# A change to a kernel

A Trainium2 kernel in raw Bass. Each change is traced through the code before it is run; then its result is given, and at the end why.

## The inputs

From the reference program:

~~~python
D_MODEL = 1024
BATCH = 1
SEQ = 256
DEPTH = 2
CTX_LEN = 256
GRID_W = 64
N_MOD = 6
RMS_EPS = 1e-6
NEG_INF = -1e30
D_POOL = D_MODEL // 2
POOL_WINDOWS = (2, 4, 8, 16)
D_POOL_GROUP = D_POOL // len(POOL_WINDOWS)
NA_HEAD_DIM = 64
D_NA = D_MODEL - D_POOL
NA_HEADS = D_NA // NA_HEAD_DIM
WIN_R = 8
WIN_C = 16
D_IN_EVEN = D_POOL + 3 * D_NA
RW_HEAD = 64
RW_HEADS = D_MODEL // RW_HEAD
DECAY_LORA = 64
AAA_LORA = 64
GATE_LORA = 128
GN_EPS = 64e-5
D_FF = 4 * D_MODEL
HEAD_DIM = 64
ROPE_DIM = HEAD_DIM // 4
ROPE_THETA = 500000.0
NORM_EPS = 1e-6
NEG_INF_2 = -1e30
FORCE_SCORE = 1e6
MOBA_HEADS = D_MODEL // (2 * HEAD_DIM)
MOBA_BLOCK = 256
MOBA_TOPK = 3
MOBA_QCHUNK = 32
DIFF_HEADS = D_MODEL // (4 * HEAD_DIM)
DIFF_VDIM = 2 * HEAD_DIM
DIFF_QCHUNK = 128
MOBA_W = MOBA_HEADS * HEAD_DIM
DIFF_QK_W = DIFF_HEADS * 2 * HEAD_DIM
DIFF_V_W = DIFF_HEADS * DIFF_VDIM
EVEN_IN = 3 * MOBA_W + 2 * DIFF_QK_W + DIFF_V_W
EVEN_MIX = MOBA_W + DIFF_V_W
NSA_GROUP = 4
CMP_BLOCK = 32
def setup_inputs(seed=0):
    out = dict(first_inputs(seed))
    for name, value in second_inputs(seed + 1).items():
        if name != "x":
            out[name + "_2"] = value
    return out
def setup_inputs(seed=0):
    import zlib
    import numpy as np
    out = dict(_drawn_inputs(seed))
    spreads = {}
    factors = {'ev_rpb': 8.0,
     'rw_w1': 8.0,
     'rw_w2': 8.0,
     'rw_a0': 3.521,
     'rw_a1': 4.479,
     'rw_a2': 4.112,
     'rw_kk': 3.099,
     'rw_lnb': 8.0,
     'norm1_g_2': 8.0,
     'norm2_g_2': 4.039,
     'final_g_2': 2.894,
     'ev_lambda_2': 8.0,
     'ev_subln_g_2': 8.0,
     'od_cmp_pos_2': 6.59,
     'od_cmp_b1_2': 8.0,
     'od_cmp_b2_2': 8.0,
     'moe_bg_2': 8.0,
     'moe_be_2': 8.0}
    for name, (base, spread) in spreads.items():
        noise = np.random.default_rng([zlib.crc32(name.encode()), seed]).standard_normal(out[name].shape)
        drawn = base * np.exp(spread * noise) if base else spread * noise
        out[name] = jnp.asarray(drawn.astype(out[name].dtype))
    for name, factor in factors.items():
        out[name] = (out[name] * factor).astype(out[name].dtype)
    return out
~~~

## The kernel

This version passes the check below. Parts that the changes do not touch are left out, as marked.

~~~python
import numpy as np
import concourse.bass as bass
from concourse import mybir
from contextlib import ExitStack
FP32 = mybir.dt.float32
FP32R = mybir.dt.float32r
INT32 = mybir.dt.int32
ALU = mybir.AluOpType
ACT = mybir.ActivationFunctionType
AX = mybir.AxisListType
P = 128
D = 1024
KT = D // P
SEQ = 256
CTX, X = 0, 1
# ... lines 16 to 22 left out
PAIRS = KT
# ... lines 24 to 30 left out
CONST_COLS = {}
def _const(name, width, _at=[0]):
# ... lines 33 to 88 left out
PARAM_COLS = {}
def _param(name, width, _at=[0]):
# ... lines 91 to 99 left out
def columns(v):
    v = np.asarray(v)
    return v.reshape(-1, P).T
# ... lines 103 to 128 left out
def weight_blocks(a):
# ... lines 130 to 153 left out
    for layer in range(2):
        blocks = []
        for e in range(N_EXPERTS):
            both = np.concatenate([np.asarray(a["moe_w_gate_2"][layer, e]), np.asarray(a["moe_w_up_2"][layer, e])], 1)
# ... lines 158 to 160 left out
    taken = dict.fromkeys(g, 0)
# ... lines 162 to 188 left out
def small_weights(a):
    tall = lambda w: np.asarray(w).reshape(KT, P, P).transpose(1, 0, 2).reshape(P, D)
    pair = lambda w: tall(np.concatenate([np.asarray(w)[0, 0], np.asarray(w)[0, 1]], 1))
    stack = lambda w: np.asarray(w)[0].reshape(P, D)
    pool = np.asarray(a["ev_pool_w"])[0].transpose(1, 0, 2).reshape(P, 512)
    return np.ascontiguousarray(np.concatenate(
        [pair(a["rw_w1"]), pair(a["rw_a1"]), tall(a["rw_g1"]), stack(a["rw_w2"]), stack(a["rw_a2"]),
# ... lines 196 to 231 left out
        self.taken = {}
# ... lines 233 to 236 left out
    def step(self, *event, by=1, sem=None):
        s = sem or self.counter
        self.count[s] = self.count.get(s, 0) + by
        self.own = (s, self.count[s])
        if event:
            self.mark(*event)
        return self.semaphore(s), by
    def mark(self, *event):
        assert event not in self.events.at, event
        self.events.at[event] = self.own
    def wait_ge(self, name, value):
        if name is not None and self.reached.get(name, 0) < value:
            self.reached[name] = value
            self.eng.wait_ge(self.semaphore(name), value)
def bass_two_blocks(nc, weights, consts, params, small, bias, pool_inv, x_t, out_t, events):
    ctx = ExitStack()
    with ctx:
# ... lines 254 to 258 left out
        def after(*event):
            if not events.known:
                return None, 0
            return events.known[event]
        sb = lambda name, width: ctx.enter_context(nc.sbuf_tensor(name, [P, width], FP32))
# ... lines 264 to 271 left out
        def cn(name, a=0, w=None, rows=slice(0, P)):
            at, width = CONST_COLS[name]
            return CN[rows, at + a:at + (a + w if w else width)]
        def pr(name, a=0, w=None, rows=slice(0, P)):
            at, width = PARAM_COLS[name]
            return PR[rows, at + a:at + (a + w if w else width)]
# ... lines 278 to 285 left out
        def psum(bank, a=0, w=512, rows=slice(0, P)):
            return ps[rows, bank, a:a + w]
        XT = area(0, 2, KT, SEQ)
        HT = area(4096, 2, KT, SEQ)
        YT = area(8192, 2, KT, SEQ)
        SQ = area(12288, 2, KT, SEQ)
        RS = area(16384, 2, SEQ)
        FREE = 16896
        SMALL = ARENA - 6144
        ARENA_AT = nc.sbuf_base - 4 * ARENA
        def rounded(name, at, *dims):
            n = int(np.prod(dims))
            assert at + n <= ARENA, (name, at, dims)
            t = nc.alloc_sbuf_tensor_at(name, [P, n], FP32R, offset=ARENA_AT + 4 * at)
            if len(dims) == 1:
                return t[:, :]
            names = "abcd"[:len(dims)]
            return t[:, :].rearrange(f"p ({' '.join(names)}) -> p {' '.join(names)}", **dict(zip(names, dims)))
# ... lines 304 to 340 left out
        def slot(j, k, width, a=0, w=None, rows=slice(0, P)):
            at = (j % N_SLOTS) * SLOT + k * width + a
            return ring[rows, at:at + (w or width)]
        bank_state = {"next": 0, "holder": [None] * 8, "open": list(range(7))}
        def take_bank(pe, key, banks=None):
# ... lines 346 to 353 left out
        def bank_of(key):
            return events.where_known.get(key, 0)
# ... lines 356 to 367 left out
            while pe.later and pe.later[0] < j_next - lag:
                m, n = mod_of(pe.later.pop(0))
                if (m, n) == (1, FIRST_MODS):
                    mod_fold(pe, 1, 0, 4)
                mod_sum(pe, m, n)
        def next_block(pe, name):
            j = block_of[name][pe.taken.get(name, 0)]
            pe.taken[name] = pe.taken.get(name, 0) + 1
            side_blocks(pe, j)
            pe.wait_ge(*after("block", j))
            assert pe.at_block == j
            pe.at_block += 1
# ... lines 380 to 385 stand in the diff
                self.pairs = [(rounded(f"{phase}_w_high{i}", a, SLOT), rounded(f"{phase}_w_low{i}", b, SLOT))
                              for i, (a, b) in enumerate(places)]
                self.ahead = len(places) - 1
            def pair(self, j):
                return self.pairs[self.blocks.index(j) % len(self.pairs)]
            def high(self, act, i):
                if i >= len(self.blocks):
                    return
                j, n = self.blocks[i], len(self.pairs)
                act.wait_ge(*after("block", j))
                if i >= n:
                    act.wait_ge(*after("multiplied", self.blocks[i - n]))
                nc.scalar.activation(self.pair(j)[0], slot(j, 0, SLOT), ACT.Copy).then_inc(*act.step("high", j))
            def low(self, v, i):
# ... lines 400 to 404 left out
                nc.vector.tensor_tensor(self.pair(j)[1], slot(j, 0, SLOT), self.pair(j)[0], ALU.subtract).then_inc(*v.step("used", j))
# ... lines 406 to 413 left out
            def columns(self, pe, j, width, a, out, tiles, high, low, start=True, stop=True, check=False, norm=None, seg=None,
                        parts=None):
                terms = [(0, high, "h_high"), (1, high, None), (0, low, "h_low")]
                for n, (part, x, ready) in enumerate(terms):
                    for k in range(tiles):
                        if norm and ready:
                            pe.wait_ge(*after(ready, norm, k, *([] if seg is None else [seg])))
                        if parts and ready:
                            pe.wait_ge(*after(*parts[0 if n == 0 else 1], k))
                        at = k * width + a
                        ins = nc.tensor.matmul(out, self.pair(j)[part][:, at:at + P], x(k),
# ... lines 425 to 430 stand in the diff
                    t = slice(tt_ * P, (tt_ + 1) * P)
                    for n, (x, part) in enumerate([(XHI, 0), (XHI, 1), (XLO, 0)]):
                        for k in range(KT):
                            ins = nc.tensor.matmul(psum(b, tt_ * 256, 256), x[:, k, t],
                                                   self.pair(j)[part][:, k * 256:(k + 1) * 256],
                                                   start=(n == 0 and k == 0), stop=(n == 2 and k == KT - 1))
                ins.then_inc(*pe.step(*key))
                pe.mark("multiplied", j)
        def x_high(k):
# ... lines 440 to 445 stand in the diff
        def mod_vecs(m, n):
            return (CTX, X) if m == 0 or (m == 1 and n < FIRST_MODS) else (X,)
        def mod_bank(pe, m):
            key = ("mod", m, 0)
            if bank_state["holder"][7] != key:
                if bank_state["holder"][7] is not None:
                    held = bank_state["holder"][7]
                    pe.wait_ge(*after("taken", "mod", held[1], 2 if held[1] in (0, 3) else 0))
                bank_state["holder"][7] = key
# ... lines 455 to 477 left out
        def mod_copied(q, m, first, last):
            q.wait_ge(*after("mod_moved", m, 2 * last - 1))
            nc.scalar.activation(COPIES[m, first], psum(7), ACT.Copy).then_inc(*q.step("mod_copied", m, first))
# ... lines 481 to 496 left out
        def fold_vector(v, *event):
            v.wait_ge(*after("consts"))
            nc.vector.tensor_reduce(FOLD, cn("ident").rearrange("p (g h) -> p h g", g=4)[:, 0:24], AX.X, ALU.add).then_inc(
# ... lines 500 to 607 left out
        def rms_scalar(act, key, src, segs, inputs, meanwhile=None):
            act.stage("norm")
            for e in inputs:
                act.wait_ge(*after(*e))
            for seg in segs:
                nc.scalar.activation(SQ[:, seg, 0:4, :], src[:, seg, 0:4, :], ACT.Square).then_inc(*act.step("squares_low", key, seg))
# ... lines 614 to 621 left out
        def rms_vector(v, key, src, segs, inputs, meanwhile=None):
            v.stage("norm")
# ... lines 624 to 627 left out
            if meanwhile is not None:
                meanwhile()
                v.stage("norm")
# ... lines 631 to 633 left out
        def rms_tensor(pe, key, segs):
            pe.stage("norm")
# ... lines 636 to 658 left out
        def squares_of(key, segs, k):
            if key in ("y_x01", "y_x02", "n1_1"):
                place = SQ_HIGH
            elif key == "y_x11":
                return SQ[:, CTX, k, :]
            else:
                place = SQ
            return place[:, :, k, :] if len(segs) == 2 else place[:, segs[0], k, :]
        SQUARES_ADDED = ("y_x01", "y_x02", "y_x11", "y_x12", "n2_2", "n2_3")
        ADDED = 6
        def squares_added_pool(g_, key, segs):
# ... lines 670 to 672 left out
            for k in range(1, ADDED):
# ... lines 674 to 676 left out
                nc.gpsimd.tensor_tensor(total, total, squares_of(key, segs, k), ALU.add).then_inc(*g_.step())
# ... lines 678 to 702 left out
        def x_sums_tensor(pe, key, segs, unread=0):
# ... lines 704 to 709 left out
        def root_scalar(act, key, seg, at=0):
# ... lines 711 to 717 left out
        def y_out_scalar(act, key, segs, then=None):
            act.stage("y_out")
            for g in range(KT):
# ... lines 721 to 724 left out
                nc.scalar.activation(squares_of("y_" + key, segs, g), src, ACT.Square).then_inc(
                    *act.step("square", "y_" + key, segs[0], g))
                nc.scalar.activation(y_place(segs)(g), src, ACT.Copy).then_inc(*act.step("taken", key, g))
                if then is not None:
                    then(g)
        def x_squares_scalar(act, key, xkey, seg, x=XT):
            act.stage("norm")
            for k in range(KT):
                act.wait_ge(*after("x", xkey, seg, k))
                nc.scalar.activation(squares_of(key, [seg], k), x[:, seg, k, :], ACT.Square).then_inc(
                    *act.step("square", key, seg, k))
        def scaled_vector(v, key, m, half, seg, x=XT):
# ... lines 737 to 768 left out
        def low_vector(v, key, m, half, todo, segs):
            place = split_places(key, segs)
            for k in range(KT):
                for seg in todo:
                    v.wait_ge(*after("h_rounded", key, k, seg))
                    hi, lo = place(k, seg)
                    nc.vector.scalar_tensor_tensor(lo, HT[:, seg, k, :], mod_col(m, 3 * half, k, seg), hi,
                                                   ALU.add, ALU.subtract).then_inc(*v.step("h_low", key, k, seg))
                if todo[-1] == segs[0]:
                    v.mark("h_low", key, k)
        def normed_residual_vector(v, key, m, half, seg, x=XT):
# ... lines 780 to 804 left out
        def project_tensor(pe, key, name, moving, ready, segs, stage="project", banks=None, then=None):
# ... lines 806 to 823 left out
        def sums_behind(pe, key, segs, meanwhile=None):
# ... lines 825 to 833 left out
        def y_sums(pe, key, segs, meanwhile=None):
# ... lines 835 to 939 left out
        def att_vector_parts(v, A, between={}):
# ... lines 941 to 944 left out
            def maxima(u):
# ... lines 946 to 948 left out
                for i, (n, col, dst, w, mask, *times) in enumerate(A.pieces(u)):
# ... lines 950 to 952 left out
                    if times:
                        m, width = times
# ... lines 955 to 1013 left out
        def att_scalar(act, A, after_exp={}, after_turned={}):
# ... lines 1015 to 1025 left out
            def turned(u):
# ... lines 1027 to 1029 left out
                for n in range(0, len(blocks), 4):
# ... lines 1031 to 1037 left out
                    for i, m, w in runs:
                        nc.scalar.activation(T[0:w, u % 2, (n + i) * P:(n + i + m) * P],
                                             psum(b, i * P, m * P, slice(0, w)), ACT.Copy).then_inc(*act.step())
                    act.mark("taken", A.name, "turned", u, n // 4)
                act.mark(A.name, "T", u)
            def out(u):
                act.wait_ge(*after(A.name, "out", u))
                nc.scalar.activation(A.place(u), psum(bank_of((A.name, "out", u)), 0, P), ACT.Copy).then_inc(*act.step("taken", A.name, "out", u))
# ... lines 1046 to 1067 left out
        class Attention:
# ... lines 1069 to 1074 left out
            subtract = False
# ... lines 1076 to 1091 left out
        QA = area(FREE, 4, 512)
        KA = area(FREE + 2048, 4, 512)
# ... lines 1094 to 1128 left out
        def pool_vector(v, gi, lv):
# ... lines 1130 to 1143 left out
            else:
                nc.vector.tensor_tensor(PD[:, gi], PD[:, gi], u[:, :, 16:272], ALU.subtract).then_inc(*v.step("pooled", gi))
# ... lines 1146 to 1162 left out
        def ev_in_tensor(pe):
# ... lines 1164 to 1170 left out
            for term in range(3):
                pe.wait_ge(*after("used" if term else "high", j))
                for k in range(KT):
                    if term != 1:
                        pe.wait_ge(*after("h_low" if term else "h_high", "n1_0", k))
                    x = XLO2 if term == 2 else IN_HI
                    for i in range(2):
                        w = EV_IN.pair(j)[int(term == 1)][:, k * 256 + i * P:k * 256 + i * P + P]
# ... lines 1179 to 1183 left out
            for n in range(1, 6):
                j = EV_IN.next(pe, "ev_in")
                for i in range(2):
                    b = take_bank(pe, ("ev_in", 2 * n + i))
                    ins = EV_IN.columns(pe, j, 256, i * P, psum(b), KT, lambda k: IN_HI[:, :, k, :],
                                        lambda k: XLO2[:, :, k, :], norm="n1_0")
                    ins.then_inc(*pe.step("ev_in", 2 * n + i))
                pe.mark("multiplied", j)
            for n in range(2):
                j = EV_IN.next(pe, "ev_in")
                for seg in range(2):
                    b = take_bank(pe, ("ev_v", n, seg))
                    for half_ in range(2):
                        t = slice(half_ * P, (half_ + 1) * P)
                        for m, (x, part) in enumerate([(IN_HI, 0), (IN_HI, 1), (XLO2, 0)]):
                            for k in range(KT):
                                ins = nc.tensor.matmul(psum(b, half_ * 256, 256), x[:, seg, k, t],
                                                       EV_IN.pair(j)[part][:, k * 256:(k + 1) * 256],
# ... lines 1202 to 1204 left out
        act_copy = lambda o, i: nc.scalar.activation(o, i, ACT.Copy)
        dve_copy = lambda o, i: nc.vector.tensor_copy(o, i)
        def ev_place(g):
            if g < 4:
                return UP[:, g, :, 16:272]
            dst = QA[:, g - 4] if g < 8 else KA[:, g - 8]
            return dst.rearrange("p (s t) -> p s t", t=SEQ)
        def ev_in_scalar(act):
            act.stage("project_ev_in")
            act.wait_ge(*after("pads"))
            for n in range(8):
                EV_IN.high(act, n + EV_IN.ahead)
                if n < 6:
                    for g in (2 * n, 2 * n + 1):
                        act.wait_ge(*after("ev_in", g))
                        nc.scalar.activation(ev_place(g), psum(bank_of(("ev_in", g))).rearrange("p (s t) -> p s t", t=SEQ),
                                             ACT.Copy).then_inc(*act.step("taken", "ev_in", g))
                else:
                    for seg in range(2):
                        act.wait_ge(*after("ev_v", n - 6, seg))
                        nc.scalar.activation(VA[:, 2 * seg:2 * seg + 2, (n - 6) * 256:(n - 5) * 256],
                                             psum(bank_of(("ev_v", n - 6, seg))).rearrange("p (t c) -> p t c", c=256),
                                             ACT.Copy).then_inc(*act.step("taken", "ev_v", n - 6, seg))
# ... lines 1228 to 1279 left out
        H8_HI = rounded("quarter_high", 20992, KT, 2 * SEQ)
        H8_LO = rounded("quarter_low", 25088, KT, 2 * SEQ)
        MLP0 = Splits("mlp0", ["mlp1_0", "mlp2_0"], [(29184, 31232), (33280, 35328), (14336, 37376)])
        def mlp0_tensor(pe):
            for q in range(4):
                pe.stage(f"mlp_up{q}")
                if q == 0:
# ... lines 1287 to 1289 left out
                    for seg in (X, CTX):
                        for f in range(4):
                            j = first[f // 2]
                            ins = MLP0.columns(pe, j, 256, f % 2 * P, psum(bank_of(("x02_up", f)), seg * SEQ, SEQ), KT,
                                               lambda k: XHI2[:, seg, k, :], lambda k: XLO2[:, seg, k, :], norm="n2_0",
# ... lines 1295 to 1301 left out
                for c in range(2 if q == 0 else 0, 4):
                    j = MLP0.next(pe, "mlp1_0")
                    for i in range(2):
                        f = 8 * q + 2 * c + i
                        b = take_bank(pe, ("x02_up", f))
                        ins = MLP0.columns(pe, j, 256, i * P, psum(b), KT, lambda k: XHI2[:, :, k, :],
                                           lambda k: XLO2[:, :, k, :], norm="n2_0")
# ... lines 1309 to 1313 left out
                for c in range(4):
                    j = MLP0.next(pe, "mlp2_0")
                    for i in range(2):
                        g = 2 * c + i
                        b = take_bank(pe, ("x02_part", q, g), range(6) if q == 3 else None)
                        ins = MLP0.columns(pe, j, 256, i * P, psum(b), KT, lambda k: H8_HI[:, k], lambda k: H8_LO[:, k],
                                           parts=[("hidden_high", q), ("hidden_low", q)])
# ... lines 1321 to 1332 left out
        def mlp0_scalar(act):
            act.stage("mlp0")
            for n in range(32):
# ... lines 1336 to 1339 left out
                if r < 4:
                    tiles = (8 * q + 2 * r, 8 * q + 2 * r + 1)
                    for f in tiles:
# ... lines 1343 to 1345 left out
                        nc.scalar.activation(H8[:, f % 8], psum(bank_of(("x02_up", f))), ACT.Relu).then_inc(*act.step("taken", "x02_up", f))
                    for f in tiles:
                        act.wait_ge(*after("taken", "x02_up", f))
                        nc.scalar.activation(H8[:, f % 8], H8[:, f % 8], ACT.Square).then_inc(*act.step("squared", f))
                    for f in tiles:
                        act.wait_ge(*after("squared", f))
                        nc.scalar.activation(H8_HI[:, f % 8], H8[:, f % 8], ACT.Copy).then_inc(*act.step("quarter_high", f))
                        act.mark("hidden_high", q, f % 8)
                elif q == 0:
                    for g in (2 * r - 8, 2 * r - 7):
                        act.wait_ge(*after("x02_part", q, g))
                        nc.scalar.activation(YT[:, :, g, :], two(psum(bank_of(("x02_part", q, g)))), ACT.Copy).then_inc(*act.step("taken", "x02_part", q, g))
                elif q == 3:
                    for g in (2 * r - 8, 2 * r - 7):
                        act.wait_ge(*after("taken", "x02_part", q, g))
                        nc.scalar.activation(squares_of("y_x02", BOTH, g), YT[:, :, g, :], ACT.Square).then_inc(
# ... lines 1362 to 1364 left out
        def mlp0_vector(v):
            v.stage("mlp0")
            for n in range(32):
                q, r = divmod(n, 8)
                MLP0.low(v, n + MLP0.ahead)
                if r < 4:
                    for f in (8 * q + 2 * r, 8 * q + 2 * r + 1):
                        v.wait_ge(*after("quarter_high", f))
                        nc.vector.tensor_tensor(H8_LO[:, f % 8], H8[:, f % 8], H8_HI[:, f % 8], ALU.subtract).then_inc(*v.step("hidden_low", q, f % 8))
                elif q:
                    for g in (2 * r - 8, 2 * r - 7):
                        v.wait_ge(*after("x02_part", q, g))
                        v.wait_ge(*after("taken", "x02_part", q - 1, g))
                        y = YT[:, :, g, :]
                        nc.vector.tensor_tensor(y, y, two(psum(bank_of(("x02_part", q, g)))), ALU.add).then_inc(*v.step("taken", "x02_part", q, g))
                if n == 15:
                    mod_vectors(v, 1)
                    v.stage("mlp0b")
# ... lines 1383 to 1388 stand in the diff
            pe.stage("mlp_up")
            for g in range(0, 32, 2):
# ... lines 1391 to 1397 stand in the diff
            for g in range(KT):
                b = take_bank(pe, ("x12_down", g), range(6))
# ... lines 1400 to 1407 stand in the diff
                        pe.mark("x12_down", g)
                    ahead_mods(pe)
                if g >= 2:
                    sums_tensor(pe, "y_x12", ONE, g - 2)
            for g in range(KT - 2, KT):
                sums_tensor(pe, "y_x12", ONE, g)
            side_blocks(pe, block_of["ev2_in"][0], 0)
        def mlp_split_scalar(act):
            act.stage("mlp_up")
# ... lines 1417 to 1426 stand in the diff
                for f in (2 * i, 2 * i + 1):
                    act.wait_ge(*after("relu2", f))
# ... lines 1429 to 1439 stand in the diff
                    y_tile(i // 2 - 1)
            act.wait_ge(*after("multiplied", block_of["mlp2_1"][14]))
            EV2.high(act, 0)
            act.stage("mlp_down")
# ... lines 1444 to 1457 stand in the diff
        XX = area(8192, 2, KT, SEQ)
        MIX = [area(12288, 2, KT, SEQ), area(16896, 2, KT, SEQ)]
        KK = area(16896, KT, 512)
        KR = area(20992, KT, 512)
        VP = area(25088, 8, PAIRS, HD)
        HW, HA = area(29184, 8, 2, CHUNK), area(SMALL + 5120, 8, 2, CHUNK)
        GH = area(16384, SEQ)
        LOW = {n: area(SMALL + 1024 * i, D) for i, n in enumerate(("w1", "a1", "g1", "w2", "a2", "g2"))}
        MIX_ORDER = [("r", 0, [X]), ("k", 2, [CTX, X]), ("w", 1, [CTX, X]), ("a", 4, [CTX, X]), ("v", 3, [CTX, X]),
                     ("g", 5, [X])]
        MIX_END = {"r": ("wr", 7), "k": ("wk", 7), "v": ("wv", 3, 1), "w": ("low_w",), "a": ("low_a",)}
        K_HI, K_LO = rounded("mix_k_high", 25088, 2, KT, SEQ), rounded("mix_k_low", 16896, 2, KT, SEQ)
        WK_HI = [rounded(f"wk_w_high{i}", 30208 + 1024 * i, KT, P) for i in range(3)]
# ... lines 1471 to 1476 left out
        def wk_high(act, tiles):
            for g in tiles:
# ... lines 1479 to 1481 left out
                nc.scalar.activation(WK_HI[g % 3], wk_tile(g), ACT.Copy).then_inc(*act.step("wk_high", g))
        def wk_low(v, tiles):
            for g in tiles:
                v.wait_ge(*after("wk_high", g))
                nc.vector.tensor_tensor(wk_tile(g, low=True), wk_tile(g), WK_HI[g % 3], ALU.subtract).then_inc(
                    *v.step("wk_low", g))
        def mix_k_high(act):
            for k in range(KT):
                act.wait_ge(*after("mix", "k", k))
                nc.scalar.activation(K_HI[:, :, k, :], MIX[1][:, :, k, :], ACT.Copy).then_inc(*act.step("mix_k_high", k))
        def mix_k_low(v):
            for k in range(KT):
                v.wait_ge(*after("mix_k_high", k))
                nc.vector.tensor_tensor(K_LO[:, :, k, :], MIX[1][:, :, k, :], K_HI[:, :, k, :], ALU.subtract).then_inc(
# ... lines 1496 to 1540 left out
        def mixes_vector(v):
# ... lines 1542 to 1547 left out
            def shifted_and_mixed(seg, i):
                summed, centred = {}, {}
                for k in range(KT + 2):
# ... lines 1551 to 1556 left out
                    if 1 <= k <= KT:
                        v.wait_ge(*summed[k - 1])
                        S = XX[:, seg, k - 1, :]
                        nc.vector.scalar_tensor_tensor(S, S, 0.5, HT[:, seg, k - 1, :], ALU.mult, ALU.subtract).then_inc(*v.step())
# ... lines 1561 to 1564 left out
            for i, (n, mu, segs) in enumerate(MIX_ORDER):
# ... lines 1566 to 1574 left out
                if n == "r":
                    inverse_root_vector(v, "y_x02", CTX)
                    normed_residual_vector(v, "x02", 0, 1, CTX, YT)
# ... lines 1578 to 1580 left out
                    scaled_vector(v, "n1_1", 1, 0, CTX, YT)
# ... lines 1582 to 1602 left out
        def rw_out(q, name, tiles, copy):
            q.stage("project_" + name)
            for g in tiles:
                q.wait_ge(*after(name, g))
                w = SEQ if name == "wr" else 512
                dst = RR[:, g] if name == "wr" else KR[:, g]
                copy(dst, psum(bank_of((name, g)), 0, w)).then_inc(*q.step("taken", name, g))
                q.mark(name + "_out", g)
        def rwv_out(q, share, copy, then):
            for jj in range(4):
# ... lines 1613 to 1616 left out
                for late in range(2):
                    src = psum(b, 0, 512, half(late)).rearrange("p (t a o i) -> p t a o i", t=2, o=2, i=HD)
                    dst = VP[:, 4 * seg:4 * seg + 4].rearrange("p (t c) a i -> p t c a i", c=2)[:, :, late, 2 * jj:2 * jj + 2]
                    for odd in range(2):
                        copy(dst[half(odd)], src[:, :, :, odd, :]).then_inc(*q.step())
# ... lines 1622 to 1627 left out
        def heads_vector(v):
            v.wait_ge(*v.own)
            nc.vector.memset(HEADS, 0.0).then_inc(*v.step())
            nc.vector.tensor_reduce(HEAD_OF, cn("ident").rearrange("p (g h) -> p h g", g=4)[:, 0:16], AX.X, ALU.add).then_inc(
# ... lines 1632 to 1725 left out
        def features_scalar(act):
            def squares(tiles):
                for t in tiles:
                    act.wait_ge(*after("wk_out", t))
                    nc.scalar.activation(root_of(t), KR[:, t], ACT.Square, scale=pr("kk", t, 1)).then_inc(*act.step("kk_squares", t))
# ... lines 1731 to 1745 left out
            for n, fn, dst in (("w", ACT.Tanh, HW), ("a", ACT.Copy, HA)):
                act.wait_ge(*after("low_" + n))
                src = psum(bank_of(("low_" + n,))).rearrange("p (a b) -> p a b", b=CHUNK)
                nc.scalar.activation(dst[half(0), :, 0, :], src[half(0)], fn).then_inc(*act.step())
                for c in range(8):
                    nc.scalar.activation(dst[half(1), c, 1, :], src[half(1), place_of(c, 1)], fn).then_inc(*act.step())
# ... lines 1752 to 1824 left out
        def bank3(key, w=64):
            return psum(bank_of(key)).rearrange("p (a b) -> p a b", b=w)
        def pairs_matmul(pe, key, terms, width=64, pairs=range(PAIRS), ready=()):
# ... lines 1828 to 1861 left out
        def turned_out(act, key, dst):
            act.wait_ge(*after(*key))
            nc.scalar.activation(dst, bank3(key), ACT.Copy).then_inc(*act.step("taken", *key))
# ... lines 1865 to 2006 left out
        def wkv_scalar(act, first):
# ... lines 2008 to 2024 left out
            def system_out(n, dst, c, d):
                act.wait_ge(*after(n, c, d))
                nc.scalar.activation(WK[dst][:, d], bank3((n, c, d)), ACT.Copy).then_inc(*act.step("taken", n, c, d))
                act.mark(n + "_out", c, d)
            def seeded(c, d):
                act.wait_ge(*after("inverse_t", c, d, 0))
                act.wait_ge(*after("inverse_t", c - 1, d, LEVELS - 1))
                nc.scalar.activation(psum(INVERSE_BANKS[d], 0, 256), flat(WK["XI"][:, d]), ACT.Copy).then_inc(
                    *act.step("seeded", c, d))
            def gate_out(part):
                act.wait_ge(*after("gate", part))
                act.wait_ge(*after("gamma", 7, 1))
                nc.scalar.activation(GATE[:, 2 * part:2 * part + 2], psum(bank_of(("gate", part))).rearrange(
                    "p (a b) -> p a b", b=SEQ), ACT.Copy).then_inc(*act.step("taken", "gate", part))
            def inverse_out(c, d, lv):
                act.wait_ge(*(after("inverse", c, d, lv) if lv < LEVELS - 1 else after("grown", c, d, lv)))
                src = psum(INVERSE_BANKS[d], 0, 256)
                if lv < LEVELS - 1:
                    nc.scalar.activation(flat(WK["XI"][:, d]), src, ACT.Copy).then_inc(*act.step("inverse_t", c, d, lv))
                else:
                    nc.scalar.activation(WK["INVERSE"][:, d, :, 32 * (1 - d):32 * (1 - d) + 32],
                                         src.rearrange("p (a b) -> p a b", b=32), ACT.Copy).then_inc(
                        *act.step("inverse_t", c, d, lv))
            def last_z_out(c, d):
                act.wait_ge(*after("z", c, d, LEVELS - 1))
                nc.scalar.activation(last_z(d), psum(bank_of(("z", c, d, LEVELS - 1)), 0, 256).rearrange(
                    "p (a b) -> p a b", b=32), ACT.Copy).then_inc(*act.step("taken", "z", c, d, LEVELS - 1))
# ... lines 2052 to 2062 left out
            for c in range(8):
# ... lines 2064 to 2067 left out
                for lv in range(1, LEVELS):
# ... lines 2069 to 2084 left out
                    if lv < 5 and not ahead:
# ... lines 2086 to 2088 left out
                        nc.scalar.activation(VT[:, 2 * part:2 * part + 2], psum(bank_of(("vt", part))).rearrange(
                            "p (a b) -> p a b", b=SEQ), ACT.Copy).then_inc(*act.step("taken", "vt", part))
# ... lines 2091 to 2106 left out
        def wkv_vector(v, part):
# ... lines 2108 to 2179 left out
                        nc.vector.tensor_copy(ys, src).then_inc(*v.step("taken", "y", c, d))
# ... lines 2181 to 2225 left out
            def level_masked(c, d, lv):
                v.wait_ge(*after("z", c, d, lv))
                both = [P, PAIRS, 2, 32]
# ... lines 2229 to 2322 left out
        def readout_scalar(act):
            act.stage("readout")
            for part in range(4):
                act.wait_ge(*after("yc", part))
                nc.scalar.activation(YSQ[:, 2 * part:2 * part + 2], psum(bank_of(("yc", part))).rearrange(
                    "p (a b) -> p a b", b=SEQ), ACT.Square).then_inc(*act.step("yc_square", part))
# ... lines 2329 to 2357 left out
        def rope_pool(g_, key, g, raw, dst, ready):
            g_.wait_ge(*after(*ready))
            nc.gpsimd.tensor_tensor(dst, raw, cn("cos"), ALU.mult).then_inc(*g_.step(key + "_cos", g))
        def rope_vector(v, key, g, raw, dst):
# ... lines 2362 to 2365 left out
            nc.vector.tensor_tensor(dst, dst, raw, ALU.add).then_inc(*v.step(key + "_roped", g))
# ... lines 2367 to 2393 left out
        def ev2_scalar(act):
            act.stage("project_ev2")
            for i, (kind, n) in enumerate(E2_BLOCKS):
                EV2.high(act, i + EV2.ahead)
                if kind == "t":
                    for g in (2 * n, 2 * n + 1):
                        act.wait_ge(*after("e2", g))
                        nc.scalar.activation(RAW[:, g], psum(bank_of(("e2", g)), 0, SEQ), ACT.Copy).then_inc(*act.step("taken", "e2", g))
# ... lines 2402 to 2404 left out
                "p (a b) -> p a b", b=256), ACT.Copy).then_inc(*act.step("taken", "e2v", n))
# ... lines 2406 to 2415 left out
        def ev2_vector(v):
# ... lines 2417 to 2428 left out
            nc.vector.tensor_tensor(LF[:, 6:7], LF[:, 5:6], LF[:, 4:5], ALU.subtract).then_inc(*v.step())
# ... lines 2430 to 2459 left out
        class DifferentialAttention(CausalAttention):
# ... lines 2461 to 2463 left out
            subtract = True
# ... lines 2465 to 2492 left out
        def subln_scalar(act):
            act.stage("head_norm")
            act.wait_ge(*act.own)
            for h in range(4):
                nc.scalar.activation(RAW[:, h], OB[:, h], ACT.Square).then_inc(*act.step("head_square", h))
# ... lines 2498 to 2514 left out
        PLACES_R = rounded("places", 18432, 2, WINDOWS * P)
# ... lines 2516 to 2555 left out
        def moe_tensor(pe, l):
# ... lines 2557 to 2590 left out
            for k in range(KT):
# ... lines 2592 to 2597 left out
                ins.then_inc(*pe.step("pair", l, k))
# ... lines 2599 to 2610 left out
            def gate_up(u, between=None):
                rank, e, w, ups, _ = unit_of(u)
                b = take_bank(pe, ("gu", l, u), [6, 7])
                for n, i in enumerate(ups):
                    hi, lo = use(i)
                    for kk in range(4):
                        k = 4 * n + kk
                        if w < 2:
                            pe.wait_ge(*after("taken", "pair", l, k))
# ... lines 2620 to 2632 left out
            def turn(u):
                pe.wait_ge(*after("hidden", l, u))
# ... lines 2635 to 2709 left out
        def moe_vector(v, l):
# ... lines 2711 to 2714 left out
            def step(ins):
                ins.then_inc(*v.step())
                v.wait_ge(*v.own)
# ... lines 2718 to 2735 left out
            tt(R["less"], GL, four(R["max"]), ALU.subtract).then_inc(*v.step("group_less", l))
# ... lines 2737 to 2759 left out
            def one_hot(a, n):
                slots = sort_const("slot").unsqueeze(1).unsqueeze(1).to_broadcast([P, 2, n, P])
                own = R["places"][:, :, a:a + n].unsqueeze(3).to_broadcast([P, 2, n, P])
                dst = PLACES_R[:, :, a * P:(a + n) * P].rearrange("p t (w s) -> p t w s", s=P)
                return tt(dst, slots, own, ALU.is_equal)
            one_hot(0, 2).then_inc(*v.step("places", l, 0))
            for n in (0, 2, 1, 3):
                t, c = n // 2, slice((n % 2) * 512, (n % 2) * 512 + 512)
                v.wait_ge(*after("token_high", l, n))
                tt(TOK[1][:, t, c], psum(bank_of(("h_t", l, n))), TOK[0][:, t, c], ALU.subtract).then_inc(
# ... lines 2770 to 2772 left out
            for k in range(1, KT, 2):
                v.wait_ge(*after("pair", l, k))
                nc.vector.tensor_copy(XS[:, :, k, 0:SEQ], psum(bank_of(("pair", l, k))).rearrange(
                    "p (a b) -> p a b", b=SEQ)).then_inc(*v.step("taken", "pair", l, k))
# ... lines 2777 to 2786 left out
            tt(R["less2"], R["max2"], R["max1"], ALU.subtract).then_inc(*v.step("top_less", l))
# ... lines 2788 to 2803 left out
            def slots_low(w):
                for n, b in enumerate(y_banks(w)):
                    c = slice(n * 512, n * 512 + 512)
                    v.wait_ge(*after("slots_y_high", l, w, n))
                    tt(YS[1][:, w % 2, c], psum(b), YS[0][:, w % 2, c], ALU.subtract).then_inc(
                        *v.step("taken", "slots_y", l, w, b))
                v.mark("slots_y_low", l, w)
            for u in range(N_UNITS):
# ... lines 2812 to 2819 left out
                nc.vector.scalar_tensor_tensor(AE[:, u % 3], SG[:, u % 3], R["weights"][:, w, e:e + 1], psum(b, SEQ, SEQ),
                                               ALU.mult, ALU.mult).then_inc(*v.step("hidden", l, u))
# ... lines 2822 to 2829 left out
                tt(AT_LO[:, u % 3], psum(b, 0, SEQ), AT_HI[:, u % 3], ALU.subtract).then_inc(*v.step("hidden_split", l, u))
# ... lines 2831 to 2847 left out
        def moe_scalar(act, l):
            act.stage(f"router{l}")
            R = ROUTE
            for n in (0, 2, 1, 3):
                t, c = n // 2, slice((n % 2) * 512, (n % 2) * 512 + 512)
                act.wait_ge(*after("h_t", l, n))
                nc.scalar.activation(TOK[0][:, t, c], psum(bank_of(("h_t", l, n))), ACT.Copy).then_inc(
                    *act.step("token_high", l, n))
            load_table(act, ACT.Exp)
            for k in range(0, KT, 2):
                act.wait_ge(*after("pair", l, k))
                nc.scalar.activation(XS[:, :, k, 0:SEQ], psum(bank_of(("pair", l, k))).rearrange("p (a b) -> p a b", b=SEQ),
                                     ACT.Copy).then_inc(*act.step("taken", "pair", l, k))
            MOE[l].high(act, 0)
            for k in range(KT):
                act.wait_ge(*after("rest", l, k, 0))
                nc.scalar.activation(XS[:, 0, k, SEQ:], psum(bank_of(("rest", l, k, 0)), 0, 3 * P), ACT.Copy).then_inc(
# ... lines 2865 to 2875 left out
            def slots_high(w):
# ... lines 2877 to 2879 left out
                for n, b in enumerate(y_banks(w)):
                    nc.scalar.activation(YS[0][:, w % 2, n * 512:n * 512 + 512], psum(b), ACT.Copy).then_inc(
                        *act.step("slots_y_high", l, w, n))
            for u in range(N_UNITS):
# ... lines 2884 to 2886 left out
                if u >= 3:
                    act.wait_ge(*after("hidden", l, u - 3))
                nc.scalar.activation(SG[:, u % 3], psum(b, 0, SEQ), ACT.Silu).then_inc(*act.step("silu", l, u))
                if u == 1:
                    for n in range(3):
                        act.wait_ge(*after("places_t", l, n))
                        m = min(2, WINDOWS - 2 * n)
                        nc.scalar.activation(PLACES_T[:, 2 * n:2 * n + m, :], psum(bank_of(("places_t", l, n)), 0, m * SEQ).rearrange(
                            "p (a b) -> p a b", b=SEQ), ACT.Copy).then_inc(*act.step("taken", "places_t", l, n))
# ... lines 2896 to 2903 left out
                nc.scalar.activation(AT_HI[:, u % 3], psum(b, 0, SEQ), ACT.Copy).then_inc(*act.step("hidden_t_high", l, u))
# ... lines 2905 to 2956 left out
        def od_scalar(act):
            act.stage("project_od")
            for b_, (kind, n) in enumerate(OD_BLOCKS):
                OD.high(act, b_ + OD.ahead)
                if b_ == 3:
                    for k in range(KT):
                        act.wait_ge(*after("h_low", "n1_3", k))
                        nc.scalar.activation(HT[:, X, k, :], HT[:, X, k, :], ACT.Identity,
                                             bias=mod_col(3, 0, k, X)).then_inc(*act.step("h", "n1_3", k, X))
                if kind == "q":
                    for g in (2 * n, 2 * n + 1):
                        act.wait_ge(*after("odq", g))
                        nc.scalar.activation(RQ[:, g], psum(bank_of(("odq", g)), 0, SEQ), ACT.Copy).then_inc(*act.step("taken", "odq", g))
# ... lines 2970 to 2980 left out
                "p (a b) -> p a b", b=256), ACT.Copy).then_inc(*act.step("taken", "odv", n))
# ... lines 2982 to 3071 left out
        CW = area(FREE + 4300, 32, 32)
# ... lines 3073 to 3100 left out
        def compressed_maxima(v):
# ... lines 3102 to 3106 left out
            for odd in range(2):
                src = psum(bank_of(("compressed", odd)), 0, 256).rearrange("p (a q n) -> p a q n", q=2, n=16)
                dst = CW[:, 16 * odd:16 * odd + 16, :].rearrange("p (a q) n -> p a q n", q=2)
# ... lines 3110 to 3192 left out
        BOTH, ONE = [CTX, X], [X]
# ... lines 3194 to 3256 left out
            x_sums_tensor(pe, "n2_1", ONE, 5)
# ... lines 3258 to 3461 left out
~~~

## The check

Each version is built for the chip and then run in the instruction-level simulator with its race detector on. The run must end, and the outputs must be finite and agree with the reference within bounds. A version can fail by a data race, a semaphore race, a deadlock, NaN or inf, wrong values, a read of memory that it has not written, or a refusal by the build. The simulator fills memory that was never written with NaN and refuses most reads of bytes that still belong to an earlier tile.

## Change 1, to the kernel above

~~~diff
--- before.py
+++ after.py
@@ -380,6 +380,7 @@
             return j
         XHI = rounded("h_high", 0, KT, SEQ)
         XLO = rounded("h_low", 4096, KT, SEQ)
+        X_BOTH = rounded("h_both", 0, 2, 2, KT, SEQ)
         class Splits:
             def __init__(self, phase, names, places):
                 self.blocks = [j for j, n in enumerate(order) if n in names]
@@ -425,6 +426,14 @@
                                                start=start and n == 0 and k == 0,
                                                stop=stop and n == 2 and k == tiles - 1, skip_group_check=check)
                 return ins
+            def columns_beside(self, pe, j, width, a, b, tiles, both, start=True, stop=True):
+                for k in range(tiles):
+                    nc.tensor.matmul(psum(b), self.pair(j)[0][:, k * width + a:k * width + a + P], both(k),
+                                     start=start and k == 0, stop=False)
+                for k in range(tiles):
+                    ins = nc.tensor.matmul(psum(b, 0, SEQ), self.pair(j)[1][:, k * width + a:k * width + a + P],
+                                           both(k)[:, 0], start=False, stop=stop and k == tiles - 1)
+                return ins
             def tokens(self, pe, j, key):
                 b = take_bank(pe, key)
                 for tt_ in range(2):
@@ -440,6 +449,8 @@
             return XHI[:, k, :]
         def x_low(k):
             return XLO[:, k, :]
+        def x_both(k):
+            return X_BOTH[:, :, 0, k, :]
         MOD = [MD[:, 96 * m:96 * m + 96].rearrange("p (t s) -> p t s", s=2) for m in range(4)]
         SC = ctx.enter_context(nc.sbuf_tensor("silu_c", [P, 24], FP32))
         MACC = area(12288, 4, 2, 256)
@@ -1383,6 +1394,7 @@
             side_chains(v, block_of["wr"][0])
         HID_HI = rounded("hidden_high", FREE, 32, SEQ)
         HID_LO = rounded("hidden_low", FREE + 8192, 32, SEQ)
+        HID_BOTH = rounded("hidden_both", FREE, 2, 32, SEQ)
         RELU, RELU2 = area(14336, 3, SEQ), area(14336 + 3 * SEQ, 3, SEQ)
         MLP = Splits("mlp", ["mlp1_1", "mlp2_1"], [(33280, 35328), (37376, 8192)])
         def mlp_split_tensor(pe):
@@ -1391,7 +1403,10 @@
                 j = MLP.next(pe, "mlp1_1")
                 for i in range(2):
                     b = take_bank(pe, ("x12_up", g + i))
-                    ins = MLP.columns(pe, j, 256, i * P, psum(b, 0, SEQ), KT, x_high, x_low, norm="n2_1")
+                    if g == 0:
+                        ins = MLP.columns(pe, j, 256, i * P, psum(b, 0, SEQ), KT, x_high, x_low, norm="n2_1")
+                    else:
+                        ins = MLP.columns_beside(pe, j, 256, i * P, b, KT, x_both)
                     ins.then_inc(*pe.step("x12_up", g + i))
                 pe.mark("multiplied", j)
             pe.stage("mlp_down")
@@ -1400,8 +1415,8 @@
                 for part in range(2):
                     j = MLP.next(pe, "mlp2_1")
                     pe.wait_ge(*after("hidden", "x12", 16 * part + 15))
-                    ins = MLP.columns(pe, j, P, 0, psum(b, 0, SEQ), 16, lambda k: HID_HI[:, part * 16 + k],
-                                      lambda k: HID_LO[:, part * 16 + k], start=part == 0, stop=part == 1)
+                    ins = MLP.columns_beside(pe, j, P, 0, b, 16, lambda k: HID_BOTH[:, :, part * 16 + k, :],
+                                             start=part == 0, stop=part == 1)
                     ins.then_inc(*pe.step())
                     pe.mark("multiplied", j)
                     if part == 1:
@@ -1417,10 +1432,16 @@
             for i in range(16):
                 MLP.high(act, i + MLP.ahead)
                 for f in (2 * i, 2 * i + 1):
-                    act.wait_ge(*after("x12_up", f))
-                    nc.scalar.activation(RELU[:, f % 3], psum(bank_of(("x12_up", f)), 0, SEQ), ACT.Relu).then_inc(*act.step("taken", "x12_up", f))
+                    if f < 2:
+                        act.wait_ge(*after("x12_up", f))
+                        nc.scalar.activation(RELU[:, f % 3], psum(bank_of(("x12_up", f)), 0, SEQ), ACT.Relu).then_inc(
+                            *act.step("taken", "x12_up", f))
+                        act.mark("relu", f)
+                    else:
+                        act.wait_ge(*after("taken", "x12_up", f))
+                        nc.scalar.activation(RELU[:, f % 3], RELU[:, f % 3], ACT.Relu).then_inc(*act.step("relu", f))
                 for f in (2 * i, 2 * i + 1):
-                    act.wait_ge(*after("taken", "x12_up", f))
+                    act.wait_ge(*after("relu", f))
                     if f >= 3:
                         act.wait_ge(*after("hidden", "x12", f - 3))
                     nc.scalar.activation(RELU2[:, f % 3], RELU[:, f % 3], ACT.Square).then_inc(*act.step("relu2", f))
@@ -1429,11 +1450,9 @@
                     nc.scalar.activation(HID_HI[:, f], RELU2[:, f % 3], ACT.Copy).then_inc(*act.step("hidden_high", f))
             act.stage("mlp_down")
             def y_tile(g):
-                act.wait_ge(*after("x12_down", g))
-                src = psum(bank_of(("x12_down", g)), 0, SEQ)
-                nc.scalar.activation(squares_of("y_x12", ONE, g), src, ACT.Square).then_inc(
+                act.wait_ge(*after("taken", "x12_down", g))
+                nc.scalar.activation(squares_of("y_x12", ONE, g), YT[:, X, g, :], ACT.Square).then_inc(
                     *act.step("square", "y_x12", X, g))
-                nc.scalar.activation(YT[:, X, g, :], src, ACT.Copy).then_inc(*act.step("taken", "x12_down", g))
             for i in range(16):
                 MLP.high(act, 16 + i + MLP.ahead)
                 if i and i % 2 == 0:
@@ -1444,14 +1463,31 @@
             y_tile(KT - 1)
         def mlp_split_vector(v):
             v.stage("mlp_up")
+            def hidden_low(f):
+                v.wait_ge(*after("hidden_high", f))
+                nc.vector.tensor_tensor(HID_LO[:, f], RELU2[:, f % 3], HID_HI[:, f], ALU.subtract).then_inc(*v.step("hidden", "x12", f))
+            def halves_added(dst, key):
+                b = bank_of(key)
+                v.wait_ge(*after(*key))
+                nc.vector.tensor_reduce(dst, psum(b).rearrange("p (h t) -> p t h", h=2), AX.X, ALU.add).then_inc(
+                    *v.step("taken", *key))
             for i in range(16):
                 MLP.low(v, i + MLP.ahead)
-                for f in (2 * i, 2 * i + 1):
-                    v.wait_ge(*after("hidden_high", f))
-                    nc.vector.tensor_tensor(HID_LO[:, f], RELU2[:, f % 3], HID_HI[:, f], ALU.subtract).then_inc(*v.step("hidden", "x12", f))
+                if i:
+                    for f in (2 * i, 2 * i + 1):
+                        if f >= 3:
+                            v.wait_ge(*after("relu2", f - 3))
+                        halves_added(RELU[:, f % 3], ("x12_up", f))
+                    for f in (2 * i - 2, 2 * i - 1):
+                        hidden_low(f)
+            for f in (30, 31):
+                hidden_low(f)
             v.stage("mlp_down")
             for i in range(16):
                 MLP.low(v, 16 + i + MLP.ahead)
+                if i and i % 2 == 0:
+                    halves_added(YT[:, X, i // 2 - 1, :], ("x12_down", i // 2 - 1))
+            halves_added(YT[:, X, KT - 1, :], ("x12_down", KT - 1))
             side_chains(v, block_of["ev2_in"][0])
             EV2.low(v, 0)
         RR = area(0, KT, SEQ)
~~~

### Trace

1. The diff, hunk by hunk.
- Hunk 1: new FP32R tensor "h_both", `X_BOTH`, at arena 0, dims (2,2,KT,SEQ).
- Hunk 2: `columns_beside`, with 512-column matmuls into `psum(b)`, then 256-column matmuls into `psum(b, 0, SEQ)`.
- Hunk 3: `x_both(k)` = `X_BOTH[:, :, 0, k, :]`.
- Hunk 4: new FP32R tensor "hidden_both" at FREE, dims (2,32,SEQ).
- Hunk 5: up projection uses `columns_beside` for g ≥ 2, without `norm`.
- Hunk 6: down projection uses `columns_beside` on `HID_BOTH`.
- Hunk 7: ScalarE Relu works in place on `RELU` for f ≥ 2; new event "relu".
- Hunk 8: `y_tile` squares `YT` and loses its copy.
- Hunk 9: VectorE `halves_added` reduces the banks into `RELU` and `YT` and owns "taken"; `hidden_low` moves one trip later.

2. Addresses of the aliases. `X_BOTH` has 2·2·8·256 = 8192 elements, and index [a,0,k] sits at a·4096 + k·256. For a=0 that is `XHI[:, k]` (at 0), for a=1 it is `XLO[:, k]` (at 4096). `HID_BOTH[a, f]` sits at FREE + a·8192 + f·256, matching `HID_HI` and `HID_LO`. `rounded` places both with `alloc_sbuf_tensor_at` over existing bytes, so no space is added. The moving pattern is [128, 2, 256] with an outer step of 4096 or 8192 elements. That stays inside the row, below the 32768 step that the Trainium skill ("SBUF — State Buffer") says fails at code generation.

3. Who writes those bytes, under which name? ScalarE writes `HID_HI[:, f]` as "hidden_high" and VectorE writes `HID_LO[:, f]` as "hidden_low". The writers of `XHI`/`XLO` go through `split_places`, which is left out. No printed line writes "h_both" or "hidden_both". Does a matmul reading a name that was never written count as a read of unwritten bytes? The check refuses most reads of bytes that still belong to an earlier tile. Under the old code each matmul operand carried its writer's name: `x_high` returns `XHI`, `H8_HI` is written and read as itself, and so are `K_HI` and `PLACES_R`. The kernel declares a separate FP32R name for each such buffer and uses it on both sides. After the change the first read of "h_both" (g=2, k=0) meets bytes last written through another tensor. The printed lines do not close this suspicion.

4. Accumulation. Up, g=2: k=0 has `start=True` over 512 columns, one full bank, so the bits are cleared and then set on all 512 columns. k=1..7 add. The second loop adds Wlo·xhi onto columns 0..255 with `start=False`. The left half holds Whi·xhi + Wlo·xhi, the right half Whi·xlo: the three terms of `columns`. Down: part 0 starts at k=0, part 1 has `start=False` and adds on set bits, and `stop` falls on its last 256-column matmul. Columns 256..511 get no `stop`; the Trainium skill ("PSUM — Partial Sum Buffer") says the last-matmul flag has no observable effect. Whether the group check (`skip_group_check`) accepts mixed widths is not printed. The arithmetic is sound.

5. The reduce. `"p (h t) -> p t h", h=2` gives [128, 256, 2], and `AX.X` adds the pair into [128, 256] fp32. It has one PSUM input on VectorE and an SBUF output, both legal.

6. Dropped `norm` waits. g=0 still runs `columns(..., norm="n2_1")`, which waits on "h_high" and "h_low" for k=0..7 on the PE queue. Every later matmul is issued behind those waits. In the down part `after("hidden","x12",15)` and `(…,31)` remain; "hidden" f follows "hidden_high" f, and the VectorE counter covers the lower f. Both reads are ordered.

7. `RELU` slots. VectorE trip i=1 writes slot 2 (f=2) and slot 0 (f=3). f=3 waits on "relu2" 0, the last reader of slot 0. f=2 has no wait: is `RELU` slot 2 (14336+512..767) still in use by an earlier phase? The old writer, ScalarE, waited on "x12_up" 2; VectorE waits on the same event in `v.wait_ge(*after(*key))`. The bytes lie in `SQ[:, X, 2]`, whose squares feed the n2_1 sums, and those precede "h_high", which precedes "x12_up" 2. Trip 8: f=16 waits on "relu2" 13 (slot 1), f=17 on "relu2" 14 (slot 2). Trip 15: f=30, 31 wait on 27, 28. ScalarE's in-place Relu waits on "taken", and Square waits on "relu". For f<2 `act.mark("relu", f)` reuses the step just taken. No unordered pair appears.

8. `RELU2` slots and cycles. Square f waits on "hidden" f−3. ScalarE trip 1: Square 3 needs "hidden" 0, issued in VectorE trip 1 after halves 2 and 3, which need only "relu2" 0 and the PE. ScalarE trip 2: Square 5 needs "hidden" 2, from VectorE trip 2 after halves 4 and 5, which need "relu2" 1 and 2 from trips 0 and 1. In general trip i of VectorE needs ScalarE results of trips ≤ i−1.

9. Weight pairs. Two places give `ahead` = 1. `MLP.low(v, i+1)` needs `high(i+1)`, issued at the head of ScalarE trip i, which waits on "multiplied" of block i−1. That block needs `low(i−1)` from VectorE trip i−2. The PE's `take_bank` needs "taken" of a bank several tiles back, from earlier trips or phases; its body is left out. Trip 15 issues `low(16)` before halves 30 and 31; `high(16)` waits on block 14, already multiplied. The chain advances.

10. Down phase. VectorE trip i=2 does `low(18)`, then halves of g=0, needing block 17, whose low came in trip 1. ScalarE trip 2 does `high(19)` (waits on block 17), then `y_tile(0)` waits on VectorE trip 2, which needed `high(18)` from trip 1. With `range(6)`, g=6 reuses the bank of g=0, taken long before. The last halves need block 31, with `low(31)` from trip 14. No cycle forms.

11. `YT` against the second pair. (37376, 8192) puts its low half at 8192 with SLOT = 35328−33280 = 2048, so 8192..10239, which is `YT[:, CTX]`. `YT[:, X]` is 10240..12287, disjoint. Squares go to `SQ[:, X, g]` at 14336+256g, over `RELU`/`RELU2`; `y_tile(0)` follows "taken" of g=0, which VectorE issues after `hidden_low(31)`. The printed reader of `YT`, `y_tile`, finds "taken","x12_down" by that event name, now on VectorE's counter; the other readers are left out.

12. Weighing. Values, waits, slots and banks close in steps 4 to 11. The open point is step 3: two new names are read by the PE with no writer under them, on every schedule, first at g=2 of the up projection. A refusal of the mixed-width group is possible but rests on unprinted behaviour, so it ranks lower. The forecast is that the first matmul on `x_both(0)` is refused as a read of bytes held by another tensor.

Verdict before the run: it reads memory that it has not written, or goes out of bounds (chance of passing: 42 in 100).

### Result

The version read memory that it had not written, or went out of bounds.

~~~text
RuntimeError: Attempt to read data for sbuf tensor h_both_51 (id: 14) accessed memory that's potentially conflicting with
  - h_high_49 (line 299, 
~~~

## Trying a fix

Step 3 found it: `h_both_51` is read through `X_BOTH` while `h_high_49`, the `XHI` alias, holds the bytes; the message is cut after "line 299". One tensor must serve writers and readers, so the halves become views. `HID_BOTH` has the same slip.

~~~diff
--- before.py
+++ after.py
@@ -379,7 +379,6 @@
             pe.at_block += 1
             return j
-        XHI = rounded("h_high", 0, KT, SEQ)
-        XLO = rounded("h_low", 4096, KT, SEQ)
         X_BOTH = rounded("h_both", 0, 2, 2, KT, SEQ)
+        XHI, XLO = X_BOTH[:, 0, 0], X_BOTH[:, 1, 0]
         class Splits:
             def __init__(self, phase, names, places):
@@ -1393,7 +1392,6 @@
                     v.stage("mlp0b")
             side_chains(v, block_of["wr"][0])
-        HID_HI = rounded("hidden_high", FREE, 32, SEQ)
-        HID_LO = rounded("hidden_low", FREE + 8192, 32, SEQ)
         HID_BOTH = rounded("hidden_both", FREE, 2, 32, SEQ)
+        HID_HI, HID_LO = HID_BOTH[:, 0], HID_BOTH[:, 1]
         RELU, RELU2 = area(14336, 3, SEQ), area(14336 + 3 * SEQ, 3, SEQ)
         MLP = Splits("mlp", ["mlp1_1", "mlp2_1"], [(33280, 35328), (37376, 8192)])
~~~

Every write through `XHI`, `XLO`, `HID_HI` or `HID_LO` now carries the name that the wide matmuls read, at unchanged addresses. `X_BOTH` also spans bytes 2048 to 4095 in elements, where `XT[:, X]` lives; this is harmless if ownership follows accessed bytes. The larger risk is a fault hidden so far: columns 256 to 511 never receive `stop`, and a group check may object. A pass is somewhat more likely than not. Chance of passing: 68 in 100.

The patched version passed the check.

The run confirms that one name for the writers and the readers of these bytes ends the refusal, and that the missing `stop` on columns 256 to 511 passes here; the patched version was not run on a chip. Addresses and waits are unchanged, so the program does the same work as before: the patch mends only the ownership record that the check keeps, and nothing is given up. "Every write through" `XHI` leans on the left-out `split_places`. "bytes 2048 to 4095 in elements" should read elements. The `HID_BOTH` hunk was not tested alone.

## Why change 1 failed

The rule comes from the message and the check: for most reads, bytes that still belong to one tensor may not be read through another, even at the same address. Before the change, printed overlays such as `H8_HI` were written and read under one name. Only the checker objects: `rounded` places both names at the same offset, and the "h_high" and "h_low" waits at g=0 precede the read on the PE queue.

The trace in hindsight. Step 3 decided it. Step 10 is off by one in its block numbers. With `ahead` = 1, `MLP.low(v, 16 + i + MLP.ahead)` at i=2 is `low(19)`, not `low(18)`, and the low of block 17 came in trip 0, not trip 1. VectorE trip 2 therefore needs `high(19)` from ScalarE trip 2, not `high(18)` from trip 1. The general sentence of step 8 likewise leaves out `low(i+1)`, which needs `high(i+1)` from ScalarE trip i, as step 9 says. ScalarE issues `high(19)` ahead of `y_tile(0)`, so the finding that no cycle forms stands. Step 3 leaned on the left-out `split_places` for the writers of `XHI`/`XLO`; steps 9 and 11 leaned on the left-out `take_bank` body and `YT` readers, and said so. The doubt of step 4 about the mixed-width group is settled for this check: the failing version got past the build, and the patched version passed with `columns_beside` and the waits of steps 6 to 11 unchanged. Whether the second unwritten name, "hidden_both", fails alone was not run.

To carry over. When a change adds a wider view over buffers placed with `alloc_sbuf_tensor_at`, check which tensor name writes those bytes before the first read. In this simulator most reads need those bytes to be written through the tensor that is read, for example by making the old names slices of it; for them a write through a separate allocation at the same address does not serve.
